# A change to a kernel

A Trainium2 kernel in raw Bass. Each change is traced through the code before it is run; then its result is given, and at the end why.

## The inputs

From the reference program:

~~~python
D_MODEL = 2048
BATCH = 1
SEQ = 256
DEPTH = 1
MIX_WIDTH = D_MODEL
MLA_WIDTH = D_MODEL // 2
HGRN_WIDTH = MIX_WIDTH - MLA_WIDTH
MLA_HEADS = 8
MLA_V_DIM = MLA_WIDTH // MLA_HEADS
MLA_NOPE_DIM = 128
MLA_ROPE_DIM = 64
MLA_Q_RANK = D_MODEL // 4
MLA_KV_RANK = D_MODEL // 8
ROPE_BASE = 10000.0
Q_BLOCK = 128
HGRN_HEADS = 8
HGRN_KEY_DIM = 128
HGRN_VAL_DIM = HGRN_WIDTH // HGRN_HEADS
HGRN_QK_WIDTH = HGRN_HEADS * HGRN_KEY_DIM
HGRN_CHUNK = 64
D_FF = 4 * D_MODEL
NORM_EPS = 1e-6
N_MOD = 6
IN_WIDTH = MLA_Q_RANK + MLA_KV_RANK + MLA_ROPE_DIM + 3 * HGRN_QK_WIDTH + 2 * HGRN_WIDTH
GRID_W = 64
WIN_R = 8
WIN_C = 16
ATTN_HEADS = 8
HEAD_DIM = 128
D_ATTN = ATTN_HEADS * HEAD_DIM
D_CONV = D_MODEL // 2
CONV_WIDTH = 31
CONV_PAD = CONV_WIDTH // 2
D_FF_2 = -(-8 * D_MODEL // (3 * 256)) * 256
EPS = 1e-6
IN_SPLITS = [D_ATTN, D_ATTN, D_ATTN, D_CONV, D_CONV, D_MODEL, D_MODEL]
N_IN = sum(IN_SPLITS)
_drawn_inputs = setup_inputs
def setup_inputs(seed=0):
    out = dict(first_inputs(seed))
    for name, value in second_inputs(seed + 1).items():
        if name != "x":
            out[name + "_2"] = value
    return out
def setup_inputs(seed=0):
    import zlib
    import numpy as np
    out = dict(_drawn_inputs(seed))
    spreads = {}
    factors = {'post_mix_g': 2.77,
     'pre_mlp_g': 2.831,
     'post_mlp_g': 2.819,
     'q_norm_g': 8.0,
     'kv_norm_g': 5.683,
     'hgrn_norm_g': 12.739,
     'hgrn_lb_logits_fwd': 3.093,
     'hgrn_lb_logits_bwd': 3.414,
     'rpb_2': 2.677,
     'conv_ln_b_2': 3.74,
     'b_dw_2': 2.782}
    for name, (base, spread) in spreads.items():
        noise = np.random.default_rng([zlib.crc32(name.encode()), seed]).standard_normal(out[name].shape)
        drawn = base * np.exp(spread * noise) if base else spread * noise
        out[name] = __import__('jax').numpy.asarray(drawn.astype(out[name].dtype))
    for name, factor in factors.items():
        out[name] = (out[name] * factor).astype(out[name].dtype)
    return out
~~~

## The kernel

This version passes the check below. Parts that the changes do not touch are left out, as marked.

~~~python
from contextlib import ExitStack
import numpy as np
import concourse.bass as bass
from concourse import mybir
F32 = mybir.dt.float32
F32R = mybir.dt.float32r
I32 = mybir.dt.int32
U8 = mybir.dt.uint8
ALU = mybir.AluOpType
ACT = mybir.ActivationFunctionType
AX = mybir.AxisListType
P = 128
T = 256
D = 2048
DT = D // P
HEADS = 8
KT = 4
CW = 256
NK = 2
NW = 512
SLOTS = 4
MW = 1024
# ... lines 23 to 31 left out
OPENING_GROUPS = 2 * DT // 8
# ... lines 33 to 39 left out
N_MOD = 6
# ... lines 41 to 48 left out
ROUND_TAPS = 10, 4, 17
# ... lines 50 to 61 left out
C_IDENT, C_FLIP, C_RT, C_WIN, C_FREQ, C_HEAD = 0, 128, 256, 320, 384, 385
C_STRIPS = C_HEAD + 2 * HEADS
C_COLS = C_STRIPS + 1
STRIP = 32
STRIPS = P // STRIP
# ... lines 67 to 101 left out
    def __init__(self, w, act, row_tile=0, row_tiles=DT, col0=0, width=CW, tiles=(0, P), out=None,
                 kind="plain", step=CW, tmp=None):
        self.w, self.act, self.row_tile, self.row_tiles = w, act, row_tile, row_tiles
        self.col0, self.width, self.tiles, self.out, self.kind = col0, width, tiles, out, kind
        self.step, self.tmp = step, tmp
        self.by_token = kind.startswith("tokens")
        depth = NK if self.by_token else KT
        self.chunks = [(k, min(depth, row_tiles - k)) for k in range(0, row_tiles, depth)]
class Phase:
    def __init__(self, name, iters, body, side=(), outer=False):
        self.name, self.iters, self.body, self.side = name, iters, body, list(side)
        self.chunks = [(b, k0, kn) for b, (lin, _, _) in enumerate(body) for k0, kn in lin.chunks]
        if outer:
            self.chunks.sort(key=lambda c: c[1])
        self.n_chunks = len(self.chunks)
        self.n_panels = len(body)
        self.slot_uses = [sum(j % SLOTS == s for j in range(self.n_chunks)) for s in range(SLOTS)]
# ... lines 119 to 122 left out
    for ph in phases:
        ph.piece0 = pieces
# ... lines 125 to 129 left out
    for ph in phases:
        ph.chunk0, ph.use0, ph.panel0, ph.extra0, ph.half0 = chunks, list(uses), panels, extras, halves
        ph.last_before = list(last)
        for s in range(SLOTS):
            uses[s] += ph.slot_uses[s] * ph.iters
        ph.n_extra = sum(EXTRA[lin.kind] for lin, _, _ in ph.body)
# ... lines 136 to 143 left out
def build(nc, d, out):
    ctx = ExitStack()
    with ctx:
        at = [-(-nc.sbuf_base // 32) * 32]
        SBUF_END = nc.sbuf_usable_end
        def place(name, shape, dt, offset=None):
            size = int(np.prod(shape[1:])) * {F32: 4, F32R: 4, I32: 4, U8: 1}[dt]
            size = -(-size // 32) * 32
            if offset is None:
                offset = at[0]
                at[0] += size
            assert offset + size <= SBUF_END, (name, offset, size)
            return nc.alloc_sbuf_tensor_at(name, shape, dt, offset=offset)
        def sem(name):
            return ctx.enter_context(nc.semaphore(name))
# ... lines 159 to 167 left out
        big = at[0]
# ... lines 169 to 173 left out
        ones = place("ones", [P, P], F32)
        silu_c = place("silu_c", [P, 2 * DT], F32)
        mods = place("mods", [P, N_MOD * DT], F32)
# ... lines 177 to 184 left out
        gate_col = place("gate_col", [P, DT], F32)
# ... lines 186 to 193 left out
        size_tile = T * 4
        ps = ctx.enter_context(nc.psum_tensor("ps", [P, 8, 512], F32))
        ident = consts[:, C_IDENT:C_IDENT + P]
# ... lines 197 to 200 left out
        mod_acc_2 = place("mod_acc_2", [P, 2, MW], F32, big + 48 * size_tile)
        mod_acc = place("mod_acc", [P, 2, MW], F32, big + 64 * size_tile)
# ... lines 203 to 223 left out
        ang = place("ang", [P, 3, T], F32, big + 90 * size_tile)
        pos_i = place("pos_i", [P, T], I32, big + 93 * size_tile)
# ... lines 226 to 231 stand in the diff
        xh_1 = place("xh_1", [P, 2, D], F32, big)
        row_1 = place("row_1", [P, D], F32, big + 16 * size_tile)
        ff_half = D_FF // 2 // P
        ff1 = place("ff1", [P, ff_half, 2, T], F32R, big)
        y_2 = place("y_2", [P, 2, D], F32, big + 2 * ff_half * size_tile)
        row_2 = place("row_2", [P, D], F32, big + (2 * ff_half + DT + 4) * size_tile)
# ... lines 238 to 248 left out
        y_3 = place("y_3", [P, 2, D], F32, big + 16 * size_tile)
        row_3 = place("row_3", [P, D], F32, big + 32 * size_tile)
# ... lines 251 to 254 left out
        y_4 = place("y_4", [P, 2, D], F32, acts_at)
        row_4 = place("row_4", [P, D], F32, big + 2 * (D_FF2 // P) * size_tile)
# ... lines 257 to 272 left out
        w_or = lin(d["w_out"][0], acts[:, HEADS:], row_tile=HEADS, row_tiles=HEADS, width=NW, step=NW,
                   kind="tokens_add")
# ... lines 275 to 315 left out
        landed = [sem(f"landed{s}") for s in range(SLOTS)]
# ... lines 317 to 323 left out
        row_out = sem("row_out")
        mod_landed = [sem(f"mod_landed{s}") for s in range(MOD_SLOTS)]
# ... lines 326 to 331 stand in the diff
        sigmoid_ready = sem("sigmoid_ready")
        def chunk_seq(ph, it, j):
            return ph.chunk0 + it * ph.n_chunks + j
        def freed(ph, it, j, first):
            if j >= SLOTS:
                return chunk_seq(ph, it, j - SLOTS) + 1
            if first:
                before = ph.last_before[j % SLOTS]
                return None if before is None else before + 1
            return chunk_seq(ph, it - 1, max(i for i in range(ph.n_chunks) if i % SLOTS == j % SLOTS)) + 1
        IDLE_BANK = 2 * ((by_name["w_or"].panel0 + 2) % 2)
# ... lines 343 to 348 left out
        def side_all(name):
            ph = by_name[name]
            return ph.piece0 + len(ph.side) * ph.iters
# ... lines 352 to 370 left out
        def column(name, i=0, n=1):
            return cols[:, COLUMN[name] + i:COLUMN[name] + i + n]
        def latent_gain(k):
            return column("q_norm_g", k) if k < 4 else column("kv_norm_g", k - 4)
        class Count:
            def __init__(self, sem_, base=0):
                self.sem, self.base = sem_, base
# ... lines 378 to 382 left out
        def count(name, steps):
            if name not in shared:
                shared[name] = [sem(name), 0]
            c = Count(*shared[name])
            shared[name][1] += steps
            return c
        class Split:
            def __init__(self, src, tiles, dst):
                self.src, self.tiles, self.dst = src, tiles, dst
                self.hi = count("split_hi", tiles // 2)
                self.lo = count("split_lo", tiles // 2)
        class Attention:
            def __init__(self, v, v_tok, prob, prob_t, dst, scale, bias=None, lag=1):
                self.dst = dst
                self.lag = lag
                self.v, self.v_tok, self.prob, self.prob_t = v, v_tok, prob, prob_t
                self.scale, self.bias = scale, bias
                self.v_turned = count("att_v_turned", UNITS)
                self.v_moved = count("att_v_moved", 4)
                self.scores = count("att_scores", UNITS)
                self.biased = count("att_biased", UNITS if bias is not None else 0)
                self.maxed = count("att_maxed", 2 * UNITS)
                self.exped = count("att_exped", UNITS)
                self.inverted = count("att_inverted", UNITS)
                self.normed = count("att_normed", UNITS)
                self.turned = count("att_turned", UNITS)
                self.moved = count("att_moved", UNITS)
                self.out = count("att_out", HEADS)
# ... lines 411 to 421 stand in the diff
                self.weighed = count("y_weighed", 5 if partial else 4)
                self.stat = count("y_stat", 6)
                self.added = count("x_added", 8)
                self.crossed = count("y_crossed", 8 if stream else 0)
                self.power = count("w_squared", 8 if stream else 0)
        class Turn:
            def __init__(self, xh, gain, shift=None, parked=None, halves=2):
                self.xh, self.gain, self.shift, self.parked = xh, gain, shift, parked
                self.squared = count("x_squared", 8 if halves == 1 else 0)
                self.stat = count("x_stat", 3 * halves)
                self.scaled = count("xh_scaled", 8)
                self.turned = count("xh_turned", DT)
                self.ring = count("h_ring", DT if shift else 0)
                self.hi = count("h_high", DT)
                self.lo = count("h_low", DT)
# ... lines 437 to 452 stand in the diff
        def weighed(o, half, b):
            cut = slice(b * NW, (b + 1) * NW)
            if o is o_1:
                return xh_1[:, half, cut]
            if o.partial and b == D // NW - 1:
                return o.row[:, half * NW:(half + 1) * NW]
            return o.y[:, half, cut]
        def weighed_at(o, b, half):
            ph = by_name["out_2"]
            if b < D // NW - 1:
# ... lines 463 to 472 left out
        c_sig, c_silu = map(sem, ("c_sig", "c_silu"))
        lb_diff, lb_sig, f_sig, lb_done, f_done, k_done, ksum_done, q_done = map(
            sem, ("lb_diff", "lb_sig", "f_sig", "lb_done", "f_done", "k_done", "ksum_done", "q_done"))
        diag_mm, diag_moved = map(sem, ("diag_mm", "diag_moved"))
# ... lines 477 to 479 left out
        ho_mm, ho_moved, ho_sq, ho_sum, hg_sig, hg_gate, h_out, h_hi, h_lo = map(
            sem, ("ho_mm", "ho_moved", "ho_sq", "ho_sum", "hg_sig", "hg_gate", "h_out", "h_hi", "h_lo"))
# ... lines 482 to 490 left out
        gate_ready, out_stored = map(sem, ("gate_ready", "out_stored"))
# ... lines 492 to 494 left out
        def _(sp):
# ... lines 496 to 526 left out
            def side(ph, it, n, section, r, i):
                slot = (ph.piece0 + n) % MOD_SLOTS
                if ph.piece0 + n >= MOD_SLOTS:
                    sp.wait_ge(side_products, piece_seq(ph, it, n) - (MOD_SLOTS - 1))
# ... lines 531 to 554 left out
            for g in range(8):
                half, quarter = divmod(g, 4)
                cut = slice(quarter * NW, (quarter + 1) * NW)
                sp.wait_ge(*o_4.added(g + 1))
                sp.dma_start(out[0, half * P:(half + 1) * P, cut], y_4[:, half, cut]).then_inc(out_stored, 16)
            sp.wait_ge(out_stored, 8 * 16)
        @block.gpsimd
        def _(pool):
# ... lines 563 to 565 left out
            pool.dma_start(pos_i[ROPE:P, :],
                           d["positions"][0:1, :].to_broadcast([ROPE, T])).then_inc(pos_landed, 16)
            ph = phases[0]
            for j in range(ph.n_chunks):
# ... lines 570 to 573 left out
                if j >= SLOTS:
                    pool.wait_ge(lo_ready, j - SLOTS + 1)
                pool.dma_start(wide[0][:, j % SLOTS, 0:kn, 0:lin_.width],
# ... lines 577 to 582 stand in the diff
            for k in range(DT):
                if k >= 4:
                    pool.wait_ge(*t_2.lo(k - 3))
# ... lines 586 to 591 stand in the diff
                for i in range(GRID_ROWS):
                    src = bass.AP(d["rpb_2"].tensor,
                                  (i - r + WIN_R - 1) * RPB_W + WIN_C - 1 - (GRID_W - 1),
# ... lines 595 to 600 left out
            pool.dma_start(row_3[:, :], d["mix_post_g_2"][0:1, :].to_broadcast([P, D])).then_inc(row_3_landed, 16)
            pool.wait_ge(extra, extra_all("gate_up"))
            pool.dma_start(row_4[:, :], d["ffn_post_g_2"][0:1, :].to_broadcast([P, D])).then_inc(row_4_landed, 16)
        @block.tensor
        def _(pe):
            def panel(ph, it, b, first):
# ... lines 607 to 611 left out
                for j in ids:
# ... lines 613 to 617 left out
                    for k in range(kn):
# ... lines 619 to 625 left out
                        for n, low in order:
                            c, bank = lin_.tiles[n], 2 * pair + n
                            if low:
                                mm = pe.matmul(ps[:, bank, 0:T], w_lo[:, slot, k, c:c + P], lin_.act[:, kk, 0, :],
                                               start=False, stop=at_last and n == 0, skip_group_check=True)
                            else:
                                mm = pe.matmul(ps[:, bank, :], w_hi[:, slot, k, c:c + P], lin_.act[:, kk, :, :],
                                               start=at_first, stop=at_last and n == 1, skip_group_check=True)
                    mm.then_inc(chunk_used, 1)
                    beside(ph, j, first)
            def token_chunk(ph, j, halves=(0, 1)):
# ... lines 637 to 641 left out
                for k in range(kn):
                    at_first, at_last = j == ids[0] and k == 0, j == ids[-1] and k == kn - 1
                    hi, lo = (wide[i][:, slot, k, 0:lin_.width] for i in (1, 2))
                    for half in halves:
# ... lines 646 to 649 left out
                        mm = pe.matmul(o, a_lo, hi, start=False, stop=at_last, skip_group_check=True)
                if halves[-1] == 1:
                    mm.then_inc(chunk_used, 1)
                elif j == ids[-1]:
                    mm.then_inc(last_of[ph.name].first_half.sem, 1)
            def token_panel(ph, b):
                lin_ = ph.body[b][0]
                seq = panel_seq(ph, 0, b)
                if ph.name == "in_v":
                    pe.wait_ge(mods_done, OPENING_GROUPS)
# ... lines 660 to 673 left out
            def turn(t, tiles):
                for k in tiles:
# ... lines 676 to 678 left out
                    for half in (range(2) if k >= 4 else (1,)):
                        c = k % 2 * T + half * P
                        mm = pe.transpose(ps[:, 4 + k // 2 % 4, c:c + P], t.xh[:, half, k * P:(k + 1) * P], ident)
                    mm.then_inc(t.turned.sem, 1)
            def turn_first(t):
# ... lines 684 to 694 stand in the diff
                "uq": lambda k: (lat_lo, 6), "up_0": t_2.lo, "in_c": t_3.lo, "gate_up": t_4.lo,
                "w_oa": att1.lo, "w_or": lambda k: (h_lo, -(-k // 4)), "att_o": att2.lo,
                "conv_o": lambda k: s_conv.lo(k // 2), "out_2": lambda k: s_merged.lo(k // 2),
                "down_0": relu_tiles("up_0"), "down_1": relu_tiles("up_1"),
# ... lines 699 to 701 left out
            def turn_values(tiles, done):
                for i in range(2 * HEADS):
                    half, h = divmod(i, HEADS)
                    pe.transpose(ps[:, 4 + i // 4, (i % 4) * P:(i % 4 + 1) * P],
                                 tiles[:, h, half * P:(half + 1) * P], ident).then_inc(done.sem, 1)
            def attention_step(a, scores, u):
                def pv(h):
# ... lines 709 to 711 left out
                    for s in range(2):
                        mm = pe.matmul(ps[:, 7, 0:T], a.v_tok[:, s, h, :], a.prob_t[:, h % 2, s, :],
                                       start=s == 0, stop=s == 1)
                    mm.then_inc(a.out.sem, 1)
# ... lines 716 to 720 left out
                if 0 <= v < UNITS:
# ... lines 722 to 724 left out
                    for s in range(2):
                        mm = pe.transpose(ps[:, 6, s * P:(s + 1) * P],
                                          a.prob[:, v % 2, s * P:(s + 1) * P], ident)
                    mm.then_inc(a.turned.sem, 1)
# ... lines 729 to 738 left out
            def beside(ph, j, first):
# ... lines 740 to 742 left out
                if ph.name == "in_f":
# ... lines 744 to 748 left out
                        turn_values(att1.v, att1.v_turned)
                    if j == 11:
# ... lines 751 to 775 stand in the diff
                    pe.wait_ge(summed, summed_all("in_v2"))
                if ph.name == "in_g" and j % 3 == 2 and (j + 1) // 3 < ATT_STEPS:
# ... lines 778 to 780 left out
                if ph.name == "att_o" and 1 <= j <= 4:
                    for k in (2 * j - 2, 2 * j - 1):
                        pe.wait_ge(ln_sq, k + 1)
                        pe.matmul(ps[:, 5, 0:T], ones[:, :], ring[:, k % 4, :], start=k == 0,
                                  stop=k == HEADS - 1).then_inc(ln_mm, 1)
            def turn_vectors(tiles):
                for t in tiles:
# ... lines 788 to 799 stand in the diff
                              skip_group_check=True)
            def scale_piece(block, p):
# ... lines 802 to 807 left out
                for k in range(rows):
                    turn, strip = divmod(rows * p + k, STRIPS)
                    c = DT + rows * p + k
                    mm = pe.matmul(ps[strip * STRIP:(strip + 1) * STRIP, 6, 0:w],
# ... lines 812 to 814 left out
                mm.then_inc(scale_used, 1)
            def block_columns(block):
# ... lines 817 to 825 left out
                for i in range(tiles):
                    mm = pe.matmul(ps[:, 7, i:i + 1], scale_rows[:, i * P:(i + 1) * P],
                                   consts[:, C_STRIPS:C_STRIPS + 1], start=False, stop=True, skip_group_check=True)
                if block == BLOCKS - 1:
                    mm.then_inc(mod_mm, OPENING_GROUPS)
                else:
                    mm.then_inc(opening_mm, 1)
            def turn_x(half):
                for quarter in range(4):
# ... lines 835 to 837 left out
                    for i in range(4):
                        k = 4 * quarter + i
                        mm = pe.transpose(ps[:, quarter, i * P:(i + 1) * P],
                                          t_1.xh[:, half, k * P:(k + 1) * P], ident)
                    mm.then_inc(t_1.turned.sem, 2)
# ... lines 843 to 879 left out
            def turn_latent():
                pe.wait_ge(summed, 3)
                pe.wait_ge(lat_scaled, 4)
                for k in range(7):
                    for half in range(2):
                        src = q_tok[:, half, k * P:(k + 1) * P] if k < 4 else \
                            kv_tok[:, half, (0, P, P + ROPE)[k - 4]:(P, 2 * P, 2 * P + ROPE)[k - 4]]
                        mm = pe.transpose(ps[:, k % 4, k // 4 * T + half * P:k // 4 * T + (half + 1) * P], src, ident)
                mm.then_inc(lat_turned, 1)
# ... lines 889 to 902 left out
            def diagonal():
                pe.wait_ge(summed, summed_all("in_f"))
                pe.wait_ge(mods_done, 8)
                pe.wait_ge(ksum_done, 1)
                for h in range(HEADS):
                    for half in range(2):
                        i = 2 * h + half
                        cut = slice(half * P, (half + 1) * P)
                        pe.matmul(ps[:, 4 + i // 4, (i % 4) * P:(i % 4 + 1) * P], qb[:, h, cut],
# ... lines 912 to 917 stand in the diff
                    pe.wait_ge(q_done, 2)
                if 4 <= g < 4 + N_STEPS:
# ... lines 920 to 928 left out
            def level_step(step):
# ... lines 930 to 934 left out
                for i in range(2 * HEADS):
# ... lines 936 to 938 left out
                    mm = pe.matmul(o, kk[:, h, half * P:(half + 1) * P], q_[:, :, 1 - way, :],
                                   start=True, stop=True)
                mm.then_inc(level_mm, 1)
# ... lines 942 to 950 left out
            def outputs():
                pe.wait_ge(off_moved, 4)
                for h in range(HEADS):
                    for t in range(2):
                        o = ps[:, 4 + h // 2, (h % 2) * T + t * P:(h % 2) * T + (t + 1) * P]
                        pe.matmul(o, hv_tok[:, t, h, :], a_diag[:, h, t, :], start=True, stop=False)
                        mm = pe.matmul(o, hv_tok[:, 1 - t, h, :], a_off[:, 1 - t, h, :], start=False, stop=True)
                    mm.then_inc(ho_mm, 1)
            def sum_heads():
                for h in range(HEADS):
# ... lines 961 to 964 left out
                    mm = pe.matmul(ps[0:HEADS, 4, 0:T], sel, kf[:, h, :], start=h == 0, stop=h == HEADS - 1)
                mm.then_inc(ho_sum, 1)
            def spread_heads():
                pe.wait_ge(*ho_stat(3))
                pe.wait_ge(ho_moved, 4)
                for h in range(HEADS):
                    mm = pe.matmul(ps[:, 4 + h // 2, (h % 2) * T:(h % 2 + 1) * T],
                                   consts[0:HEADS, C_IDENT + h:C_IDENT + h + 1].to_broadcast([HEADS, P]),
                                   rstd_h, start=True, stop=True)
# ... lines 974 to 984 stand in the diff
                pe.wait_ge(summed, summed_all("down_1") - 1)
                keep_warm(2 * ((by_name["down_1"].panel0 + 2) % 2), 2)
                turn_first(t_3)
                keep_warm(2 * ((by_name["down_1"].panel0 + 2) % 2), 8)
# ... lines 989 to 996 left out
            def before_att_o():
                pe.wait_ge(conv_step, TAPS * HEADS)
                pe.wait_ge(*att2.lo(HEADS))
                for k in range(HEADS):
                    mm = pe.matmul(ps[:, 4, 0:T], ones[:, :], zc[:, k, :], start=k == 0, stop=k == HEADS - 1)
                mm.then_inc(ln_mm, 1)
# ... lines 1003 to 1026 left out
        def _(act):
# ... lines 1028 to 1109 left out
            def weighed_square(o, b, half, after=None):
                last = b == D // NW - 1
                act.wait_ge(*o.squared(after if after is not None else 2 * b + 4 if o.partial else 2 * b + 3 + half))
# ... lines 1113 to 1136 left out
            def latent_high():
                act.wait_ge(lat_turned, 1)
                for k in LATENT_ORDER:
                    src = ps[:, k % 4, k // 4 * T:(k // 4 + 1) * T]
                    if k == 6:
# ... lines 1142 to 1151 stand in the diff
                    yield i, half, slice(quarter * NW, (quarter + 1) * NW)
            def turn_norm(t):
# ... lines 1154 to 1188 left out
            def turn_high(t, tiles):
                for k in tiles:
                    src = ps[:, 4 + k // 2 % 4, k % 2 * T:(k % 2 + 1) * T]
                    act.wait_ge(*t.turned((k | 1) + 1))
                    if t.shift is not None:
                        tile, c0 = t.shift
                        if k == 0:
                            act.wait_ge(mods_done, 10)
# ... lines 1197 to 1199 left out
                    else:
                        act.activation(acts[:, k, 0, :], src, ACT.Identity,
                                       scale=t.gain[:, k:k + 1]).then_inc(t.hi.sem, 1)
# ... lines 1203 to 1205 left out
            def split_tiles(s, first, end):
                for k in range(first, end, 2):
                    act.copy(s.dst[:, k:k + 2, 0, :], s.src[:, k:k + 2, :]).then_inc(s.hi.sem, 1)
            def move_values(tok, turned, moved):
                flat = tok.rearrange("p s h d -> p (s h d)")
                for i in range(4):
                    act.wait_ge(*turned(4 * i + 4))
                    act.copy(flat[:, i * 512:(i + 1) * 512], ps[:, 4 + i, :]).then_inc(moved.sem, 1)
            def attention_step(a, u):
                if u < UNITS:
                    act.wait_ge(*a.maxed(2 * u + 2))
                    if u >= 2:
                        act.wait_ge(*a.turned(u - 1))
# ... lines 1219 to 1222 left out
                if 2 <= u < UNITS + 2:
                    v = u - 2
                    h, half = divmod(v, 2)
                    act.wait_ge(*a.turned(v + 1))
# ... lines 1227 to 1230 left out
                if u >= 4 and u % 2 == 0 and (u - 4) // 2 < HEADS:
                    h = (u - 4) // 2
                    act.wait_ge(*a.out(h + 1))
                    act.copy(a.dst[:, h, 0, :], ps[:, 7, 0:T]).then_inc(a.hi.sem, 1)
            def beside(ph, it, j, first):
# ... lines 1236 to 1240 left out
                if ph.name == "in_f":
                    if j == 12:
                        move_values(att1.v_tok[:], att1.v_turned, att1.v_moved)
# ... lines 1244 to 1258 stand in the diff
                    weighed_square(o, 2, 1, 6)
                if ph.name == "in_g" and j % 3 == 2 and (j - 2) // 3 < ATT_STEPS:
                    attention_step(att2, (j - 2) // 3)
                if ph.name == "att_o":
# ... lines 1263 to 1272 left out
                    if j in (12, 13):
                        for k in range(4 * j - 48, 4 * j - 44):
                            act.wait_ge(ln_norm, k + 1)
                            act.activation(cb[:, k, :], zc[:, k, :], ACT.Sigmoid,
                                           bias=column("conv_ln_b_2", k)).then_inc(ln_sig, 1)
# ... lines 1278 to 1291 left out
            def start():
                move_vectors([0])
                act.wait_ge(cols_moved, 1)
                act.activation(silu_c[:, 0:DT], column("c", 0, DT), ACT.Sigmoid).then_inc(c_sig, 1)
# ... lines 1296 to 1298 left out
                for half in range(2):
                    for quarter in range(4):
                        act.wait_ge(*t_1.turned(8 * half + 2 * quarter + 2))
# ... lines 1302 to 1418 left out
        def _(dve):
            count = [0]
            def link(ins):
                ins.then_inc(dve_chain, 1)
                count[0] += 1
                dve.wait_ge(dve_chain, count[0])
# ... lines 1425 to 1436 left out
            def beside(ph, it, j, first):
# ... lines 1438 to 1442 left out
                if ph.name == "in_f":
                    if 4 <= j < 9:
# ... lines 1445 to 1460 stand in the diff
                if ph.name == "in_v2" and j % 2 == 1:
                    bias_step((j - 1) // 2)
# ... lines 1463 to 1470 left out
                if ph.name in ("in_qk", "in_v2", "in_g"):
                    round_ = ("in_qk", "in_v2", "in_g").index(ph.name)
                    taps, before = ROUND_TAPS[round_], sum(ROUND_TAPS[:round_])
# ... lines 1474 to 1478 left out
            def modulation(ph, it, first, n, section, r, i):
# ... lines 1480 to 1482 left out
                acc = (mod_acc_2 if section == 2 else mod_acc)[:, i, :]
# ... lines 1484 to 1486 left out
                else:
                    dve.wait_ge(side_products, piece_seq(ph, it, n) - 1)
                    ins = dve.scalar_tensor_tensor(acc, mod_w[:, slot, :], c, acc, ALU.mult, ALU.add)
                ins.then_inc(side_products, 1)
            def convolution(tile, n, done):
                tap = (PAD, *range(PAD), *range(PAD + 1, TAPS))[n]
                shift = tap - PAD
                to, end = max(0, -shift), min(T, T - shift)
# ... lines 1495 to 1660 left out
            def turn_low(o, t, before, ph):
                for k in range(DT + 2):
# ... lines 1663 to 1667 left out
                    if k >= 2:
                        n = k - 2
                        src = ps[:, 4 + n // 2 % 4, n % 2 * T:(n % 2 + 1) * T]
                        if t.shift is not None:
                            dve.wait_ge(*t.ring(n + 1))
                            less = ring[:, n % 4, :]
                        dve.wait_ge(*t.hi((n | 1) + 1))
                        if t.shift is None:
                            less = acts[:, n, 0, :].bitcast(F32)
# ... lines 1677 to 1680 left out
            def boundary(o, t, before, ph):
# ... lines 1682 to 1694 left out
                if o.partial:
                    weigh_last(o, before, 1)
                dve.wait_ge(*o.squared(8))
                half_root(y_sums, y_root, o.stat, 1)
                if not o.partial:
                    weigh_last(o, before, 1)
# ... lines 1701 to 1703 left out
                residual(o, before, x_tok, 1, [0])
                half_inverse(x_root, t.stat, 1)
# ... lines 1706 to 1712 stand in the diff
            def finish(o, ph):
                for half in range(2):
# ... lines 1715 to 1738 left out
            def scale_gain(name, scale):
                dve.scalar_tensor_tensor(gains[:, :], mods[:, scale * DT:(scale + 1) * DT], 1.0,
                                         column(name, 0, DT), ALU.add, ALU.mult).then_inc(gains_ready, 1)
                dve.wait_ge(gains_ready, BLOCKS + 1)
            def gate_gain(name, gate):
                dve.tensor_tensor(gate_col[:, :], mods[:, gate * DT:(gate + 1) * DT],
                                  column(name, 0, DT), ALU.mult).then_inc(gate_ready, 1)
# ... lines 1746 to 1750 left out
            def attention_step(a, u):
                if u < UNITS:
                    dve.wait_ge(*a.scores(u + 1))
                    src = ps[:, 4 + u % 2, 0:T]
                    if a.bias is not None:
                        if u >= 2:
                            dve.wait_ge(*a.turned(u - 1))
# ... lines 1758 to 1788 left out
            def layer_norm_step(j):
# ... lines 1790 to 1803 left out
                if 10 <= j <= 11:
                    for k in range(4 * j - 40, 4 * j - 36):
                        dve.scalar_tensor_tensor(zc[:, k, :], zc[:, k, :], column("conv_ln_g_2", k), rstd[:, :],
                                                 ALU.mult, ALU.mult).then_inc(ln_norm, 1)
                if j in (13, 14):
                    for k in range(4 * j - 52, 4 * j - 48):
                        dve.wait_ge(ln_sig, k + 1)
                        dve.wait_ge(ln_norm, k + 1)
                        dve.scalar_tensor_tensor(zc[:, k, :], zc[:, k, :], column("conv_ln_b_2", k), cb[:, k, :],
                                                 ALU.add, ALU.mult).then_inc(ln_norm, 1)
# ... lines 1814 to 1825 stand in the diff
                dve.wait_ge(c_sig, 1)
                dve.tensor_tensor(silu_c[:, DT:2 * DT], silu_c[:, 0:DT], column("c", 0, DT),
# ... lines 1828 to 1855 left out
            def shift_piece(block, p):
# ... lines 1857 to 1860 left out
                acc = mod_acc[:, 0, block % 2 * NW:block % 2 * NW + width]
# ... lines 1862 to 1872 left out
            def take_block(block):
# ... lines 1874 to 1876 left out
                if last:
                    dve.wait_ge(mod_mm, OPENING_GROUPS)
# ... lines 1879 to 1881 left out
                                       column("b_mod", DT + t0, tiles), ALU.add))
                moved = dve.tensor_tensor(mods[:, k], ps[:, 7, 4:4 + tiles], column("b_mod", t0, tiles), ALU.add)
                if last:
                    moved.then_inc(mods_done, OPENING_GROUPS)
                    dve.wait_ge(mods_done, OPENING_GROUPS)
# ... lines 1887 to 1889 left out
                dve.scalar_tensor_tensor(gains[:, k], mods[:, DT + t0:DT + t0 + tiles], 1.0,
                                         column("pre_mix_g", t0, tiles), ALU.add, ALU.mult).then_inc(gains_ready, 1)
# ... lines 1892 to 1907 left out
            def forget_step(j):
# ... lines 1909 to 1924 left out
                if j == 44:
                    dve.wait_ge(k_done, 2)
# ... lines 1927 to 1932 stand in the diff
                    dve.tensor_tensor(hq[:, :, :], hq[:, :, :], hf[:, :, :], ALU.mult).then_inc(q_done, 1)
                    dve.wait_ge(q_done, 2)
# ... lines 1935 to 1940 left out
                if g == 26:
                    dve.wait_ge(ho_sum, 1)
# ... lines 1943 to 1945 left out
                if g == 29:
                    dve.wait_ge(hg_gate, 1)
                    for i in range(2):
                        heads, banks = slice(4 * i, 4 * i + 4), slice(4 + 2 * i, 6 + 2 * i)
                        dve.wait_ge(ho_sum, 2 + i)
                        dve.scalar_tensor_tensor(qb[:, heads, :], qb[:, heads, :], column("hgrn_norm_g"),
                                                 ps[:, banks, :].rearrange("p b (h t) -> p (b h) t", t=T),
                                                 ALU.mult, ALU.mult).then_inc(h_out, 1)
                        dve.wait_ge(h_out, 2 * i + 1)
                        dve.tensor_tensor(qb[:, heads, :], qb[:, heads, :], hg[:, heads, :],
                                          ALU.mult).then_inc(h_out, 1)
                        dve.wait_ge(h_out, 2 * i + 2)
# ... lines 1958 to 2079 left out
    before = None
    for ph, after in zip(phases, [*phases[1:], None]):
# ... lines 2082 to 2086 left out
        before = (ph, ph.iters - 1, last, ph.iters == 1)
# ... lines 2088 to 2121 left out
~~~

## The check

Each version is built for the chip and then run in the instruction-level simulator with its race detector on. The run must end, and the outputs must be finite and agree with the reference within bounds. A version can fail by a data race, a semaphore race, a deadlock, NaN or inf, wrong values, a read of memory that it has not written, or a refusal by the build. The simulator fills memory that was never written with NaN and refuses most reads of bytes that still belong to an earlier tile. The race detector takes semaphore waits and drains, with what follows from them, as order. Queue order serves between TensorE's matmuls and transposes, except in the row-tile case below; on another engine it does not order a compute instruction's write after an earlier compute instruction's read, whatever the distance. It also counts as data races, when nothing orders them, two engines on one PSUM bank and 32-partition quadrant, reads included; two matmuls from different row tiles of one tiling mode into one bank and quadrant; and two Pool instructions in which different Q7 cores both read or both write the same 16 partitions, the cores being counted from each operand's start partition. A wait on an engine's compute instruction covers its earlier compute instructions. Most reads of SBUF or PSUM bytes last written under another tensor's name are refused, padding included.

## Change 1, to the kernel above

~~~diff
--- before.py
+++ after.py
@@ -226,6 +226,7 @@
         prob1 = place("prob1", [P, 2, T], F32, big + 88 * size_tile)
         prob1_t = place("prob1_t", [P, 2, 2, T], F32, big + 90 * size_tile)
         rot = place("rot", [P, 2, T], F32, big + 94 * size_tile)
+        mod_rows = place("mod_rows", [P, NW], F32, big + 94 * size_tile)
         hg = place("hg", [P, HEADS, T], F32, big + 88 * size_tile)
         kr = ring[:, 2, :]
         y_1 = place("y_1", [P, 2, D], F32, acts_at)
@@ -326,6 +327,9 @@
         more_landed = [sem(f"more_landed{s}") for s in range(MOD_SLOTS)]
         side_products = sem("side_products")
         mod_mm = sem("mod_mm")
+        rows_summed, rows_kept = sem("rows_summed"), sem("rows_kept")
+        gate_stored, row_1_landed, row_2_landed = map(sem, ("gate_stored", "row_1_landed", "row_2_landed"))
+        gate_row = nc.dram_tensor("gate_row", (2, D), F32, kind="Internal").ap()
         opening_mm, opening_mods = sem("opening_mm"), sem("opening_mods")
         mods_done = sem("mods_done")
         extra = sem("extra")
@@ -411,11 +415,9 @@
                 self.hi = count("att_hi", HEADS)
                 self.lo = count("att_lo", HEADS)
         class Tokens:
-            def __init__(self, y, row, gain=None, partial=False, row_landed=None, stream=True):
-                self.y, self.row, self.gain, self.partial, self.stream = y, row, gain, partial, stream
-                self.row_mm = count("row_mm", 1 if row_landed is None else 0)
-                self.row_moved = count("row_moved", 4 if row_landed is None else 0)
-                self.row_ready = self.row_moved(4) if row_landed is None else (row_landed, 16)
+            def __init__(self, y, row, row_landed, partial=False, stream=True):
+                self.y, self.row, self.partial, self.stream = y, row, partial, stream
+                self.row_ready = (row_landed, 16)
                 self.first_half = count("first_half", 1)
                 self.half_added = count("y_half_added", 1 if partial else 0)
                 self.squared = count("y_squared", 8)
@@ -437,16 +439,16 @@
         row_3_landed, row_4_landed = sem("row_3_landed"), sem("row_4_landed")
         t_1 = Turn(xh_0, gains, (mods, 0), x_turned, 1)
         att1 = Attention(kv1[:, :, 1, :], v1_tok, prob1, prob1_t, att_out, MLA_SCALE, lag=2)
-        o_1 = Tokens(y_1, row_1, gate_col, True)
+        o_1 = Tokens(y_1, row_1, row_1_landed, True)
         t_2 = Turn(xh_1, gains, (mods, 3 * DT))
-        o_2 = Tokens(y_2, row_2, gate_col, True)
+        o_2 = Tokens(y_2, row_2, row_2_landed, True)
         t_3 = Turn(y_2, column("mix_pre_g_2", 0, DT))
         att2 = Attention(None, v2_tok, prob2, prob2_t, heads_2, NA_SCALE, bias, lag=2)
         s_conv = Split(zc, HEADS, acts[:, HEADS:2 * HEADS])
         s_merged = Split(gate2, DT, acts)
-        o_3 = Tokens(y_3, row_3, row_landed=row_3_landed)
+        o_3 = Tokens(y_3, row_3, row_3_landed)
         t_4 = Turn(y_3, column("ffn_pre_g_2", 0, DT))
-        o_4 = Tokens(y_4, row_4, row_landed=row_4_landed, stream=False)
+        o_4 = Tokens(y_4, row_4, row_4_landed, stream=False)
         last_of = {"w_or": o_1, "down_1": o_2, "out_2": o_3, "down_2": o_4}
         by_tokens = {"w_oa": o_1, "w_or": o_1, "down_0": o_2, "down_1": o_2, "out_2": o_3, "down_2": o_4}
         ADDED = (0, 0), (1, 0), (0, 1), (1, 1), (0, 2), (1, 2), (0, 3), (1, 3)
@@ -577,6 +579,14 @@
                                lin_.w[k0 * P:(k0 + kn) * P,
                                       p0 * lin_.step + lin_.col0:p0 * lin_.step + lin_.col0 + lin_.width]
                                .rearrange("(k p) n -> p k n", p=P)).then_inc(first_landed[j % SLOTS], 16)
+            def gate_to_row(n, row, landed):
+                pool.wait_ge(gate_ready, n + 1)
+                pool.dma_start(gate_row[n, :].rearrange("(k p) -> p k", p=P), gate_col[:, :], allow_slow_non_contiguous=True).then_inc(gate_stored, 16)
+                pool.wait_ge(gate_stored, 16 * (n + 1))
+                if n == 0:
+                    pool.wait_ge(ho_sum, 1)
+                pool.dma_start(row[:, :], gate_row[n:n + 1, :].to_broadcast([P, D])).then_inc(landed, 16)
+            gate_to_row(0, row_1, row_1_landed)
             tile, c0 = t_2.shift
             pool.wait_ge(mods_done, 10)
             pool.wait_ge(*o_1.power(8))
@@ -586,6 +596,7 @@
                 pool.wait_ge(*t_2.hi(k + 1))
                 pool.tensor_scalar(ring[:, k % 4, :], acts[:, k, 0, :].bitcast(F32), tile[:, c0 + k:c0 + k + 1], None,
                                    ALU.subtract).then_inc(t_2.ring.sem, 1)
+            gate_to_row(1, row_2, row_2_landed)
             pool.wait_ge(summed, summed_all("down_1"))
             pool.wait_ge(*t_3.turned(DT))
             for r in range(GRID_ROWS):
@@ -684,11 +695,6 @@
                 for k in range(4):
                     pe.wait_ge(*t.scaled(1))
                     pe.transpose(ps[:, 4 + k // 2 % 4, k % 2 * T:k % 2 * T + P], t.xh[:, 0, k * P:(k + 1) * P], ident)
-            def spread_row(o):
-                for k in range(DT):
-                    mm = pe.matmul(ps[:, 4 + k // 4, (k % 4) * P:(k % 4 + 1) * P],
-                                   o.gain[:, k:k + 1].to_broadcast([P, P]), ident, start=True, stop=True)
-                mm.then_inc(o.row_mm.sem, 1)
             def relu_tiles(name):
                 return lambda k: (extra, by_name[name].extra0 + 3 * (k // 2))
             ready = {
@@ -751,25 +757,26 @@
                         pe.wait_ge(*att1.v_moved(4))
                     if 11 <= j < 11 + ATT_STEPS:
                         attention_step(att1, scores_1, j - 11)
-                    if j in (31, 32):
+                    if j == 31:
                         pe.wait_ge(*att1.lo(HEADS))
                         pe.wait_ge(side_products, ph.piece0 + 17)
-                        sum_mods(mod_acc_2, [j - 31], 5)
+                        sum_rows(mod_acc_2)
+                    if j == 34:
+                        turn_rows(1, 5)
                     if j == 47:
                         pe.wait_ge(side_products, side_all("in_f"))
-                        sum_mods(mod_acc, [0, 1])
+                        sum_rows(mod_acc)
                 if ph.name in ("in_hg", "w_oa"):
                     hgrn_step(j if ph.name == "in_hg" else by_name["in_hg"].n_chunks + j)
-                if ph.name == "w_or" and j == 3:
-                    pe.wait_ge(gate_ready, 1)
-                    pe.wait_ge(h_out, 2)
-                    spread_row(o_1)
-                if ph.name == "down_0" and j in (1, 2):
+                if ph.name == "w_or" and j == 11:
+                    pe.wait_ge(h_out, 4)
+                    pe.wait_ge(side_products, side_all("w_or"))
+                    sum_rows(mod_acc)
+                if ph.name == "down_0" and j == 1:
                     pe.wait_ge(side_products, side_all("up_0"))
-                    sum_mods(mod_acc, [j - 1])
-                if ph.name == "down_0" and j == 10:
-                    pe.wait_ge(gate_ready, 2)
-                    spread_row(o_2)
+                    sum_rows(mod_acc)
+                if ph.name == "down_0" and j == 3:
+                    turn_rows(4, 5)
                 if ph.name == "in_v2" and j % 2 == 1 and j < 13:
                     bias_step((j + 3) // 2)
                 if ph.name == "in_g" and j == 8:
@@ -788,12 +795,17 @@
                     rows = min(P, N_COLUMNS - t * P)
                     pe.transpose(ps[:, 4 + t // 4, (t % 4) * P:(t % 4) * P + rows], v_rows[0:rows, t, :],
                                  consts[0:rows, C_IDENT:C_IDENT + rows]).then_inc(cols_turned, 1)
-            def sum_mods(acc, groups, bank=4):
-                for g in groups:
-                    for i in range(8):
-                        mm = pe.matmul(ps[:, bank, 8 * g + i:8 * g + i + 1], acc[:, g, i * P:(i + 1) * P],
-                                       ones[:, 0:1], start=True, stop=True)
-                    mm.then_inc(mod_mm, 1)
+            def sum_rows(acc):
+                sums = acc[:].rearrange("p g n -> p (g n)")
+                for i in range(STRIPS):
+                    mm = pe.matmul(ps[i * STRIP:(i + 1) * STRIP, 4, :], ones[:, 0:STRIP],
+                                   sums[:, i * NW:(i + 1) * NW], start=True, stop=True)
+                mm.then_inc(rows_summed, 1)
+            def turn_rows(n, bank):
+                pe.wait_ge(rows_kept, n)
+                for i in range(NW // P):
+                    mm = pe.transpose(ps[:, bank, i * P:(i + 1) * P], mod_rows[:, i * P:(i + 1) * P], ident)
+                mm.then_inc(mod_mm, 2)
             def keep_warm(bank, n):
                 for _ in range(n):
                     pe.matmul(ps[:, bank, 128:384], ident, consts[:, C_IDENT:C_IDENT + 2 * P], start=True, stop=True,
@@ -912,6 +924,8 @@
                                   hq[:, h, cut], start=True, stop=True).then_inc(diag_mm, 1)
             def hgrn_step(g):
                 if g == 1:
+                    turn_rows(2, 5)
+                if g == 2:
                     diagonal()
                 if g == 4:
                     pe.wait_ge(diag_moved, 4)
@@ -974,11 +988,11 @@
                     if h % 4 == 3:
                         mm.then_inc(ho_sum, 1)
             def before_up_0():
-                pe.wait_ge(side_products, side_all("w_or"))
                 pe.wait_ge(summed, summed_all("w_or") - 1)
-                sum_mods(mod_acc, [0, 1], IDLE_BANK)
+                turn_rows(3, IDLE_BANK)
+                keep_warm(IDLE_BANK + 1, 2)
                 turn_first(t_2)
-                keep_warm(IDLE_BANK + 1, 6)
+                keep_warm(IDLE_BANK + 1, 8)
                 turn(t_2, range(8))
                 pe.wait_ge(mods_done, 10)
             def before_in_c():
@@ -1142,10 +1156,10 @@
                         act.copy(kr[ROPE:P, :], src[ROPE:P]).then_inc(kr_moved, 1)
                     else:
                         act.activation(lat[:, k, 0, :], src, ACT.Identity, scale=latent_gain(k)).then_inc(lat_hi, 1)
-            def keep_row(o):
-                for i in range(4):
-                    act.wait_ge(*o.row_mm(1))
-                    act.copy(o.row[:, i * NW:(i + 1) * NW], ps[:, 4 + i, :]).then_inc(o.row_moved.sem, 1)
+            def keep_rows(n):
+                act.wait_ge(rows_summed, n)
+                act.wait_ge(mod_mm, OPENING_GROUPS + 2 * (n - 1))
+                act.copy(mod_rows[:, :], ps[:, 4, :]).then_inc(rows_kept, 1)
             def pieces():
                 for i in range(8):
                     quarter, half = divmod(i, 2)
@@ -1244,15 +1258,19 @@
                     if 14 <= j < 14 + ATT_STEPS:
                         attention_step(att1, j - 14)
                     forget_step(j)
+                    if j == 36:
+                        keep_rows(1)
+                if ph.name == "in_hg" and j == 0:
+                    keep_rows(2)
                 if ph.name in ("in_hg", "w_oa"):
                     hgrn_step(j if ph.name == "in_hg" else by_name["in_hg"].n_chunks + j)
                 if ph.name == "w_or":
-                    if j == 6:
-                        keep_row(o_1)
                     if j == 12:
                         load_root()
-                if ph.name == "down_0" and j == 16:
-                    keep_row(o_2)
+                    if j == 15:
+                        keep_rows(3)
+                if ph.name == "down_0" and j == 5:
+                    keep_rows(4)
                 if (ph.name, j) in (("down_1", 57), ("out_2", 28)):
                     o = by_tokens[ph.name]
                     weighed_square(o, 2, 0, 6)
@@ -1445,16 +1463,17 @@
                         rope(j - 4)
                     if 14 <= j < 14 + ATT_STEPS:
                         attention_step(att1, j - 14)
-                    if j == 36:
-                        take_mods(2, 4, 5)
+                    if j == 38:
+                        take_mods(4, 5)
                         gate_gain("post_mix_g", 2)
                     forget_step(j)
                 if ph.name == "in_hg" and j == 0:
-                    take_mods(2, 6)
+                    dve.wait_ge(rows_summed, 2)
                 if ph.name == "down_1" and j == 56:
                     weighing(o_2, 2)
                 if ph.name == "down_0" and j == 7:
-                    take_mods(2, 10)
+                    take_mods(10, 5)
+                    dve.wait_ge(gate_stored, 16)
                     gate_gain("post_mlp_g", 5)
                 if ph.name in ("in_hg", "w_oa"):
                     hgrn_step(j if ph.name == "in_hg" else by_name["in_hg"].n_chunks + j)
@@ -1706,7 +1725,7 @@
                 residual(o, before, x_tok, 0, [1])
                 residual(o, before, x_tok, 1, [1])
                 if ph.name == "up_0":
-                    take_mods(2, 8, IDLE_BANK)
+                    take_mods(8, IDLE_BANK)
                     scale_gain("pre_mlp_g", 4)
                 remainder(ph, 0, 0)
                 turn_low(o, t, before, ph)
@@ -1814,12 +1833,14 @@
                 if j == 15:
                     dve.wait_ge(ln_norm, 2 * HEADS)
                     split_tiles(s_conv, 0, 4)
-            def take_mods(groups, before, bank=4):
-                dve.wait_ge(mod_mm, before + groups)
+            def take_mods(before, bank):
+                dve.wait_ge(mod_mm, before + 2)
                 at_ = 8 * before
-                dve.tensor_tensor(mods[:, at_:at_ + 8 * groups], ps[:, bank, 0:8 * groups],
-                                  column("b_mod", at_, 8 * groups), ALU.add).then_inc(mods_done, groups)
-                dve.wait_ge(mods_done, before + groups)
+                turned = ps[:, bank, :].rearrange("p (i j s) -> p j i s", j=STRIPS, s=STRIP)[:, :, :, 0]
+                to, less = (c.rearrange("p (j i) -> p j i", j=STRIPS)
+                            for c in (mods[:, at_:at_ + DT], column("b_mod", at_, DT)))
+                dve.tensor_tensor(to, turned, less, ALU.add).then_inc(mods_done, 2)
+                dve.wait_ge(mods_done, before + 2)
             def start():
                 dve.memset(spare[:, :], 1.0).then_inc(const_set, 1)
                 dve.memset(ones[:, :], 1.0).then_inc(const_set, 1)
@@ -1927,6 +1948,7 @@
                     dve.tensor_tensor(qb[:, :, :], kf[:, :, :], kb[:, :, :], ALU.add).then_inc(ksum_done, 1)
             def hgrn_step(g):
                 if g == 4:
+                    take_mods(6, 5)
                     dve.wait_ge(diag_mm, 16)
                     dve.tensor_tensor(qb[:, :, :], hq[:, :, :], hb[:, :, :], ALU.mult).then_inc(q_done, 1)
                     dve.wait_ge(q_done, 1)
~~~

### Trace

1. Hunks in order.
- `mod_rows` [P,512] F32 at tiles 94-95 of `big`, the bytes of `rot` and of `hg` heads 6-7.
- Semaphores `rows_summed`, `rows_kept`, `gate_stored`, `row_1_landed`, `row_2_landed`; DRAM `gate_row` (2, D).
- `Tokens`: `row_mm`, `row_moved` and `gain` go; `row_ready` is always `(row_landed, 16)`.
- Pool: `gate_to_row(0)` and `(1)`, `gate_col` to DRAM to `row_1` / `row_2`.
- PE: `spread_row` and `sum_mods` go; `sum_rows` (bank 4) and `turn_rows` (bank 5 or IDLE_BANK) come; the diagonal moves from g 1 to g 2.
- ACT: `keep_row` becomes `keep_rows`, at in_f 36, in_hg 0, w_or 15 and down_0 5.
- DVE: `take_mods` reads a strided bank, at in_f 38, g 4, the up_0 boundary and down_0 7; it waits `rows_summed` 2 at in_hg 0 and `gate_stored` 16 in down_0.

2. Arithmetic of the new sum. `sums` is [P,2048]; strip i puts the column sums of `sums[:, 512i:512i+512]` on partitions 32i..32i+31, M = 32, N = 512 fp32, one bank. The start partitions are 0/32/64/96, legal column tiles with K = 128. The zero region is bank × written quadrant, so each `start=True` clears only its own quadrant, as the Trainium skill's PSUM page has it. All 128 partitions are written.

3. Transpose and read. `turn_rows` block i gives ps[q, 128i+p] = mod_rows[p, 128i+q]. `"p (i j s) -> p j i s"` with s = 0 picks column 128i+32j, which holds row strip j: the sum for index 512j+128i+q, tile 4j+i. `to` is `(j i)`, so tile 4j+i. First (j=0,i=0) is tile 0; middle (2,1) reads column 192 and is tile 9; last (3,3) reads column 480 and is tile 15. The values match `acc[:, g, i*P:...]` of the removed code. Only one tensor input is in PSUM, and the output is in SBUF.

4. Counts of `mod_mm`. OPENING_GROUPS = 2·16/8 = 4. `turn_rows` raises it to 6, 8, 10, 12. `take_mods(4)` waits 6, `(6)` 8, `(8)` 10, `(10)` 12. `keep_rows(n)` waits 4, 6, 8, 10. Columns 32, 48, 64, 80 are sections 2 to 5, 16 columns each. `mods_done` goes 6, 8, 10, 12, and the waits for 8 and 10 still fit.

5. Does in_f lock? PE at beside 34 waits `rows_kept` 1, from ACT at j = 36. ACT's chunk 36 needs chunk 32 used, and `mm.then_inc(chunk_used, 1)` for chunk 34 already stands before `beside`. DVE at 38 needs chunk 34 used, which is also issued before the wait. No cycle.

6. DVE formerly waited `mod_mm` at 36, before `forget_step(36)`; now it waits at 38. Could forget steps 36 and 37 overwrite `mod_acc_2` (tiles 48-63) while PE reads it? Reuse of the slot for chunk 36 needs chunk 32's `chunk_used`, and `sum_rows(mod_acc_2)` is issued at beside 31, before chunk 32. Matmuls complete in program order, so that wait covers the read.

7. Bank 4. PE writes at in_f 31, ACT reads, PE writes again at 47: `pe.wait_ge(rows_kept, 1)` at 34 separates them. The second ACT read comes before `turn_rows(2, 5)` at g 1, hence before `diagonal()` at g 2. At w_or 11, PE waits `h_out` 4, which covers the DVE reads of banks 4-7. `turn_rows(3, ...)` waits `rows_kept` 3 before `turn_first(t_2)` writes bank 4. Down_0 repeats this with `rows_kept` 4 at j = 3.

8. Bank 5. At 34 the scores are finished, by `att1.lo(HEADS)` at 31. DVE reads at 38; PE rewrites at g 1. PE's chunks after 38 need DVE's later low halves, so the read is ordered, if DVE makes them (those lines are left out). `diagonal()` waits `mods_done` 8, produced by `take_mods(6, 5)` at DVE g 4. Can DVE reach 4 while PE stands at g 2? Chunk 4 needs chunk 0 used, and it is. DVE then waits `diag_mm` 16 after its `take_mods`, not before. No cycle.

9. `mod_rows` bytes. `rot` was used at DVE 4..8; ACT's attention waits on `a.maxed` from j = 14 lie after that. The second copy waits `mod_mm` 6, so the first transposes have read. `hg` heads 6-7 come from in_hg's later panels, after g 1 on PE. The third copy: DVE's last `hg` read is signalled by `h_out` 4, PE waits it at w_or 11 and then raises `rows_summed` 3, which ACT waits. Each PE read sees bytes last written as `mod_rows`. In down_0, `ff1` ends at 64, `y_2` at 80 and `row_2` at 92, clear of 94.

10. Does w_or 11 lock on `side_all("w_or")`? w_or has 4 panels of 4 chunks, 0..15. DVE at 15 needs chunk 11 used, which is signalled before beside 11. The last panel's half-wise pass starts only with chunk 12. The pieces finish if all are placed within j ≤ 15; their spacing is left out. ACT at 15 likewise needs only chunk 11.

11. `mod_acc` reuse. In in_hg, `dve.wait_ge(rows_summed, 2)` stands where the old wait stood. In up_0, `take_mods(8, IDLE_BANK)` waits `mod_mm` 10, past `sum_rows`. In down_0 `y_2` lies over `mod_acc`; the read at j = 1 precedes the completion of the first 16-chunk panel.

12. IDLE_BANK is now written over all 512 columns. `summed_all("w_or") - 1` frees it, and `mods_done` 10 stands before up_0's panels.

13. Gate row. Pool waits `gate_ready` 1, stores p,k to address 128k+p, waits `gate_stored` 16, then broadcasts. DMA to DMA through DRAM is thus ordered by the full count, as the DMA page demands. `gate_col` is rewritten only after `dve.wait_ge(gate_stored, 16)`. The second store cannot raise the count early, since it waits `gate_ready` 2.

14. Destination bytes. `row_1` at tiles 16-23 is written after `ho_sum` 1, when PE has read all of `kf`; which tensor lay there is left out. `row_2` at 84-91 is written after `gate_ready` 2, issued by DVE after `mod_mm` 12, hence after PE down_0 3 and ACT down_0 5. Readers use `row_ready`, already a DMA semaphore for o_3 and o_4.

15. Removed waits: PE's `gate_ready` 1 and 2 and `h_out` 2. They served `spread_row`, and `h_out` 4 replaces the last. Pool's earlier work is issued before it, and what stands behind it serves w_or and later, so its block until `ho_sum` 1 holds nothing that DVE or PE needs before then.

16. Weighing. No fault is established. The riskiest access is the early `row_1` DMA, closed by `pool.wait_ge(ho_sum, 1)` provided `kf` or older data lay there; next is the side wait at w_or 11, closed by chunk 11's earlier `chunk_used`. The forecast is that the version passes.

Verdict before the run: it passes the check (chance of passing: 77 in 100).

### Result

The version passed the check. It also gave the right result on a Trainium2 chip.

## Why change 1 passed

A near version failed with a data race:

~~~text
RaceCondition: Single-core race (core 0)
WRITE(mod_acc_81) without proper synchronization with prior op READ(mod_acc_81) which is PE instruction #1621, but this WRITE is only synchronized with PE instructions through #1620.
Prior Instruction I-4046 :  PE Matmult wait:S[side_products]>=64 out=[dt.float32@ps_set+2048:[[4096, 32], [1, 512]]] in=[dt.float32@mod_acc_81_set:[[2048, 128], [1, 512]], dt.float32@ones_58_set:[[128, 128], [1, 32]]] start_tensor_calc=True stop_tensor_calc=True tile_size=(128, 32) tile_position=(0, 0) 
[cut]
~~~

From that version to this one:

~~~diff
--- before.py
+++ after.py
@@ -1468,4 +1468,6 @@
                         gate_gain("post_mix_g", 2)
                     forget_step(j)
+                if ph.name == "in_hg" and j == 0:
+                    dve.wait_ge(rows_summed, 2)
                 if ph.name == "down_1" and j == 56:
                     weighing(o_2, 2)
~~~

The weak place is `mod_acc` between in_f and in_hg. PE reads it at `j == 47` through `sum_rows(mod_acc)`, and `modulation` on DVE later writes its next products into the same tensor. In the old kernel `take_mods(2, 6)` at in_hg 0 waited for `mod_mm` 8, so DVE could not pass before the sums were done. The change moves that call to g 4, as `take_mods(6, 5)`. The new `dve.wait_ge(rows_summed, 2)` at in_hg 0 takes over the lost order. `rows_summed` is raised on the last of the four strip matmuls, and PE matmuls complete in program order, so count 2 covers every read of the second sum.

The near version lacks exactly that wait. Its message names a write of `mod_acc_81` ordered only through PE instruction #1620, while Matmult I-4046, #1621, still reads it. That matmul has `wait:S[side_products]>=64`, output `ps_set+2048` (bank 4) and `tile_position=(0, 0)`, so it is the first strip of a `sum_rows(mod_acc)`. It is likely the one at in_f 47, since the wait that cured it asks for count 2. The deciding rule comes from the check and the message: a write after another engine's read needs a semaphore wait that covers the read.

The trace in hindsight. The forecast was right. Step 11 decided it: it found the `rows_summed` 2 wait in the place of the old one, though the last step ranked `row_1` and w_or 11 as riskier. Step 6 is false where it says "`mod_acc_2` (tiles 48-63)": 2·1024 F32 is 8192 bytes, 8 tiles of 1024, so 48-55. Its ordering argument still holds. Steps 8, 10 and 14 leaned on left-out lines: the low halves behind bank 5, the spacing of the side pieces and w_or's half-wise pass, and the earlier tenant of `row_1`. The passing run shows no race or deadlock at these, and the chip gave the right result.

To carry over. When a step that also waits on another engine is moved later or replaced, list the buffers whose reuse that wait protected, here the accumulator PE was still summing, and check that a wait covering the last read still precedes the next write.
